# A change to a kernel

A Trainium2 kernel in raw Bass. Each change is traced through the code before it is run; then its result is given, and at the end why.

## The inputs

From the reference program:

~~~python
D_MODEL = 1024
BATCH = 1
SEQ = 256
DEPTH = 2
DEC_BATCH = 8
DEC_SEQ = 8
PAST_LEN = 1024
PAGE_SIZE = 128
H_A = 4
DK_A = 64
DV_A = 128
RET_CHUNK = 128
H_B = 4
DH_B = 64
DIL_PATTERNS = ((128, 1), (512, 4), (2048, 16))
WIN_MAX = 2048
H_C = 4
DQK_C = 32
DV_C = 64
H_X = 4
DH_X = D_MODEL // H_X
N_MEM = 256
D_FF = 2816
N_BUCKETS = 32
MAX_DISTANCE = 128
BLOCK = 128
ROPE_BASE = 10000.0
LN_EPS = 1e-5
RMS_EPS = 1e-6
NEG_INF = -1e30
DEEPNORM_ALPHA = (2 * DEPTH) ** 0.25
DEEPNORM_BETA = (8 * DEPTH) ** -0.25
IN_SPLITS = (H_A * DK_A, H_A * DK_A, H_A * DV_A, H_A * DV_A, H_B * DH_B, H_B * DH_B, H_B * DH_B, H_C * 2 * DQK_C, H_C * 2 * DQK_C, H_C * DV_C)
D_IN = sum(IN_SPLITS)
D_MIX = H_A * DV_A + H_B * DH_B + H_C * DV_C
kernel_name = "hybrid_ret_dilated_diff_step"
~~~

The reference program's inputs, by name, type and shape:

~~~text
x_prompt: float32 [1, 256, 1024]
x_sample: float32 [8, 8, 1024]
mem_prompt: float32 [1, 256, 1024]
cache_diff_k: float32 [80, 2, 128, 4, 64]
cache_diff_v: float32 [80, 2, 128, 4, 64]
cache_win_k: float32 [8, 2, 1024, 4, 64]
cache_win_v: float32 [8, 2, 1024, 4, 64]
state_ret: float32 [8, 2, 4, 64, 128]
cache_mem_k: float32 [8, 2, 256, 4, 256]
cache_mem_v: float32 [8, 2, 256, 4, 256]
page_table: int32 [8, 8]
w_in: float32 [2, 1024, 3072]
w_out: float32 [2, 1024, 1024]
diff_lambda: float32 [2, 4, 32]
diff_subln_g: float32 [2, 64]
rel_bias: float32 [32, 8]
w_xq: float32 [2, 1024, 1024]
w_xk: float32 [2, 1024, 1024]
w_xv: float32 [2, 1024, 1024]
w_xo: float32 [2, 1024, 1024]
ffn1_in: float32 [2, 1024, 5632]
ffn1_out: float32 [2, 2816, 1024]
ffn2_in: float32 [2, 1024, 5632]
ffn2_out: float32 [2, 2816, 1024]
ln_g: float32 [2, 4, 1024]
ln_b: float32 [2, 4, 1024]
~~~

## The kernel

This version passes the check below. Parts that the changes do not touch are left out, as marked.

~~~python
import math
from contextlib import ExitStack
import numpy as np
import concourse.bass as bass
from concourse import mybir
F32 = mybir.dt.float32
F32R = mybir.dt.float32r
I32 = mybir.dt.int32
ALU = mybir.AluOpType
ACT = mybir.ActivationFunctionType
AX = mybir.AxisListType
P = 128
D = 1024
KD = D // P
SEQ, DB, DT = 256, 8, 8
NS = DB * DT
T = SEQ + NS
L = 2
PAST, PAGE = 1024, 128
NPG = PAST // PAGE
F = 2816
NF = F // P
HX = 4
NH = 2 * HX
NBUCKET = 32
WK = 768
OFF = PAST + DT - 1
NU = 1288
ALPHA = (2 * L) ** 0.25
LN_EPS, RMS_EPS = 1e-5, 1e-6
NEG = -1e30
LOW = -3.0e38
XSCALE = 256.0 ** -0.5
RING = 4
SEGMENTS = [("w16", 22), ("w11", 16), ("w16", 32), ("w16", 22), ("w11", 16)]
SLOTS = sum(n for _, n in SEGMENTS)
POS_FFN1, POS_MIX, POS_FFN2 = 0, 38, 70
FFN_SLOTS = NF + 2 * KD
assert SLOTS % RING == 0
MIXER = [(k, i) for k in ("diff_dec", "win_dec", "win_pro", "diff_pro") for i in range(4)]
CROSS = [(k, i) for k in ("cross_dec", "cross_pro") for i in range(4)]
ITEMS = MIXER + CROSS
NI = len(ITEMS)
BATCHES = [3 if k == "diff_dec" else 1 for k, _ in ITEMS]
BEFORE = [sum(BATCHES[:i]) for i in range(NI)]
NB = sum(BATCHES)
DVE_STEPS = 79
CHUNK_DECAY = [float(np.float32(np.exp(DT * np.log1p(-2.0 ** (-5.0 - h))))) for h in range(HX)]
class Signal:
    def __init__(self, sem, per_layer, first=0):
        self.sem, self.per_layer, self.first = sem, per_layer, first
    def upto(self, layer, n):
        return layer * self.per_layer + (self.first + n)
def view(ap, dims):
    ap = ap[:]
    return bass.AP(ap.tensor, ap.offset, [list(ap.ap[0])] + [list(d) for d in dims])
def build(nc, a, o):
    ctx = ExitStack()
    with ctx:
        def sb(name, shape, dt=F32):
            return ctx.enter_context(nc.sbuf_tensor(name, shape, dt))
        def sem(name):
            return ctx.enter_context(nc.semaphore(name))
        def signal(name, per_layer, first=0):
            return Signal(sem(name), per_layer, first)
# ... lines 66 to 68 left out
        xT_at = nc.sbuf_base
        xT = sb("xT", [P, KD, T])
        yT = sb("yT", [P, KD, T])
        tok = sb("tok", [P, 3, 1024])
        hid_at = nc.sbuf_base
# ... lines 74 to 81 left out
        s_pro = sb("s_pro", [64, HX, P])
        bias_pro = sb("bias_pro", [P, NH, 256])
        bias_dd = sb("bias_dd", [P, PAST])
        bias_dn = sb("bias_dn", [P, 4, NS])
        bias_wd = sb("bias_wd", [64, WK])
        bias_wn = sb("bias_wn", [64, 4, NS])
        decay = sb("decay", [P, HX, 256])
        decay_s = sb("decay_s", [NS, HX, NS])
        qdec = sb("qdec", [P, HX, 4, NS])
        kmask = sb("kmask", [NS, HX, DB])
        kdec = sb("kdec", [P, 2, HX])
        cos = sb("cos", [P, 3, 32])
        sin = sb("sin", [P, 3, 32])
        ident = sb("ident", [P, P])
        heads_d = sb("heads_d", [P, 256])
        heads_w = sb("heads_w", [64, 256])
        token_d = sb("token_d", [P, 4, NS])
        token_w = sb("token_w", [64, 4, NS])
        gate = sb("gate", [P, 2, T])
        params = sb("params", [P, L, 130])
        cur = sb("cur", [P, 130])
        subg = sb("subg", [P, L, 64])
# ... lines 104 to 108 left out
        lnst = sb("lnst", [P, 3, 3])
        pt = sb("pt", [1, DB * NPG], I32)
        ps = ctx.enter_context(nc.psum_tensor("ps", [P, 8, 512], F32))
        def part(name, shape, at):
            return nc.alloc_sbuf_tensor_at(name, shape, F32R, offset=at)
        w_high = part("w_high", [P, 2, 2048], cache_at)
        w_low = part("w_low", [P, 2, 2048], cache_at + 2 * 2048 * 4)
        x_high = part("x_high", [P, KD, T], s_dec_at)
        x_low = part("x_low", [P, KD, T], xT_at)
        h_high = part("h_high", [P, NF, T], hid_at)
        h_low = part("h_low", [P, NF, T], fm_at)
        hflat = hid[:, :, :].rearrange("p a b -> p (a b)")
        def tmat(r0, r1, g, c, n):
            return hflat[r0:r1, 2048 * g + c:2048 * g + c + n]
# ... lines 123 to 139 left out
        kx = fm[:, :, :].rearrange("p a b -> p (a b)")[0:NS, 0:2048].rearrange("p (h g d) -> p h g d", h=HX, g=DB)
        sq = fm[:, :, :].rearrange("p a b -> p (a b)")[:, 0:768]
        own_d = [hflat[:, 6144 + 256 * n:6400 + 256 * n] for n in range(3)] + [gate[:, 0, 0:256]]
        own_w = [tflat[0:64, 2304 + 256 * n:2560 + 256 * n] for n in range(3)] + [gate[0:64, 1, 0:256]]
        qxT = fm[:, :, 0:256]
        onehot = hflat[0:NBUCKET, 0:NU]
        counts = hflat[0:NH, 1288:1288 + NU]
        brow = hflat[0:NH, 2576:2576 + NU]
        hank_d = hflat[0:32, 3864:3864 + 1032]
        hank_w = hflat[0:32, 4896:4896 + 1032]
        rel = hflat[0:NBUCKET, 5928:5936]
        selJ = hflat[:, 5936:6064]
        sel_d = hflat[0:32, 6064:6192]
        sel_w = hflat[0:32, 6192:6256]
        mask_d = hflat[:, 6256:6288].rearrange("p (g b) -> p g b", g=4)
        mask_w = hflat[0:64, 6288:6320].rearrange("p (g b) -> p g b", g=4)
        lamv = hflat[:, 6320:6320 + 256].rearrange("p (l v d) -> p l v d", l=L, v=4)
        lamt = hflat[:, 6576:6576 + 128]
        lconst = hflat[:, 6704:6704 + 8]
        hank = tflat[:, 0:2048].rearrange("p (h c) -> p h c", h=NH)
        w_ready = [signal(f"w_ready{i}", 16 * SLOTS // RING) for i in range(RING)]
        w_used = signal("w_used", SLOTS, RING)
        k_ready = [signal(f"k_ready{i}", 16 * (4 * NPG + 8)) for i in range(2)]
        v_ready = [signal(f"v_ready{i}", 16 * (4 * NPG + 8)) for i in range(2)]
        const_in = sem("const_in")
        hank_in = sem("hank_in")
        brow_out = sem("brow_out")
        set_pe, set_act, set_dve = sem("set_pe"), sem("set_act"), sem("set_dve")
        dve_step = signal("dve_step", DVE_STEPS)
        own_set = sem("own_set")
        cur_done = signal("cur_done", 1)
        a_psum = signal("a_psum", 2 * NF)
        silu_done = signal("silu_done", 2 * NF)
        hi_w = signal("hi_w", 2 * FFN_SLOTS)
        lo_w = signal("lo_w", 2 * FFN_SLOTS)
        hi_x = signal("hi_x", 8, 4)
        lo_x = signal("lo_x", 8)
        prod_done = signal("prod_done", 2 * NF)
        hi_h = signal("hi_h", 2 * NF)
        gate_done = signal("gate_done", 2 * NF, 2)
        out_psum = signal("out_psum", 8)
        res_done = signal("res_done", 32)
        tok_psum = signal("tok_psum", 8)
        var_done = signal("var_done", 4)
        sd_done = signal("sd_done", 4)
        par_done = signal("par_done", 4)
        norm_dve = signal("norm_dve", 4)
        norm_act = signal("norm_act", 4)
        xt_psum = signal("xt_psum", 32)
# ... lines 189 to 194 left out
        tm_dve = signal("tm_dve", 9)
# ... lines 196 to 219 left out
        y_done = signal("y_done", 1)
        y_psum = signal("y_psum", 6)
        y_act = signal("y_act", 6)
        mem_in = signal("mem_in", 16)
        mk_psum = signal("mk_psum", 4)
        mk_act = signal("mk_act", 8)
        mv_psum = signal("mv_psum", 2)
        mv_dve = signal("mv_dve", 4)
        qx_psum = signal("qx_psum", 4)
        qx_act = signal("qx_act", 8)
        qc_zero = signal("qc_zero", 1)
        out_prj = signal("out_prj", 32)
        out_st = signal("out_st", 32)
        out_mem = signal("out_mem", 32)
        out_x = sem("out_x")
        def banks(b, r0, r1, n):
            return view(ps[r0:r1, b, 0:1], [[1, n]])
        def layer_of(ap, l):
            return ap[bass.ds(l, 1)].rearrange("a p c -> (a p) c")
        passed = {e: sem(f"passed_{e}") for e in ("sp", "pe", "dve")}
        def wait_apart(eng, name, awaited, value):
            eng.wait_ge(awaited, value)
            eng.sem_inc(passed[name], 1)
        block = ctx.enter_context(nc.Block())
        CONSTS = [(xT[:], "x"), (decay[:], "decay"), (decay_s[:], "decay_s"), (qdec[:], "qdec"),
                  (kmask[:], "kmask"), (kdec[:], "kdec"), (cos[:], "cos"), (sin[:], "sin"), (ident[:], "ident"),
                  (onehot, "onehot"), (counts, "counts"), (rel, "rel_bias"), (selJ, "selJ"), (sel_d, "sel_d"),
                  (sel_w, "sel_w"), (mask_d, "mask_d"), (mask_w, "mask_w"), (lconst, "lconst"),
                  (heads_d[:], "heads_d"), (heads_w[:], "heads_w"), (token_d[:], "token_d"), (token_w[:], "token_w"),
                  (pt[:], "page_table"), (params[:, :, 0:128], "ln")]
        @block.sync
        def _(sp):
            for dst, name in CONSTS:
                sp.dma_start(dst, a[name]).then_inc(const_in, 16)
            for dst, name, n in ((lamv, "diff_lambda", L * 128), (subg, "diff_subln_g", L * 64)):
                sp.dma_start(view(dst, [[1, n]]), bass.AP(a[name].tensor, 0, [[0, P], [1, n]])).then_inc(const_in, 16)
            sp.wait_ge(set_dve, 1)
            sp.dma_start(a["brow"], brow).then_inc(brow_out, 16)
            sp.wait_ge(brow_out, 16)
            for h in range(NH):
                src = bass.AP(a["brow"].tensor, h * NU + OFF - 255, [[1, P], [1, 256]])
                sp.dma_start(hank[:, h, :], src).then_inc(hank_in, 16)
            for h in range(HX):
                for dst, h0 in ((hank_w, 0), (hank_d, HX)):
                    src = bass.AP(a["brow"].tensor, (h0 + h) * NU, [[1, DT], [1, 1032]])
                    sp.dma_start(dst[DT * h:DT * h + DT, :], src).then_inc(hank_in, 16)
            sp.wait_ge(const_in, 16 * (len(CONSTS) + 2))
            with sp.Fori(0, L) as l:
                def page_numbers(g):
                    return [nc.values_load_multi_w_load_instructions(
                        pt[0:1, bass.ds(g * (2 * NPG) + b2 * NPG, NPG)], [mybir.EngineType.SP],
                        min_val=0, max_val=a["dk"].shape[0] - 1,
                        skip_runtime_bounds_check_because="a page table holds numbers of pages of its cache")[1]
                        for b2 in range(2)]
                def pages(numbers, what, ready, slot0):
                    for b2 in range(2):
                        for pg in range(NPG):
                            src = a[what][bass.ds(numbers[b2][pg], 1), bass.ds(l, 1)].rearrange("a b p c -> (a b p) c")
                            sp.dma_start(cache[:, slot0 + b2, 256 * pg:256 * pg + 256], src).then_inc(ready[b2].sem, 16)
                def diff_keys(numbers, before):
                    if before:
                        wait_apart(sp, "sp", s_psum.sem, s_psum.upto(l, before))
                    pages(numbers, "dk", k_ready, 0)
                def diff_values(numbers, before):
                    if before:
                        wait_apart(sp, "sp", o_psum.sem, o_psum.upto(l, before))
                    pages(numbers, "dv", v_ready, 2)
                def pair(name, used, before, g, ready, slot0, n):
                    sp.wait_ge(used.sem, used.upto(l, before) + g)
                    for b2 in range(2):
                        src = a[name][bass.ds(l, 1), bass.ds(g * 2 + b2, 1)].rearrange("a b p c -> (a b p) c")
                        sp.dma_start(cache[:, slot0 + b2, 0:n], src).then_inc(ready[b2].sem, 16)
                def win_keys(g):
                    pair("wk", s_psum, 4, g, k_ready, 0, 2 * WK)
                def win_values(g):
                    pair("wv", o_psum, 4, g, v_ready, 2, 2 * WK)
                def cross_keys(g, before):
                    pair("ck", s_psum, before, g, k_ready, 0, 2048)
                def cross_values(g, before):
                    pair("cv", o_psum, before, g, v_ready, 2, 2048)
                def outputs_of_projections():
                    sp.wait_ge(fm_done.sem, fm_done.upto(l, 8))
                    sp.wait_ge(tm_dve.sem, tm_dve.upto(l, 9))
                    sp.dma_start(o["fm"][bass.ds(l, 1)].rearrange("a p c t -> (a p) c t"),
                                 view(fm[:, 2, 0:1], [[4 * T, 2], [1, 2 * T]])).then_inc(out_prj.sem, 16)
                    sp.dma_start(o["tm"][bass.ds(l, 1)].rearrange("a p g c -> (a p) g c"),
                                 view(tmat(0, P, 0, 1536, 1), [[2048, 3], [1, 512]])).then_inc(out_prj.sem, 16)
                numbers = [page_numbers(0)]
                wait_apart(sp, "sp", w_used.sem, w_used.upto(l, POS_FFN1 + FFN_SLOTS))
# ... lines 309 to 326 left out
                wait_apart(sp, "sp", st_act.sem, st_act.upto(l, 1))
# ... lines 328 to 332 left out
                sp.dma_start(memT, a["memT"]).then_inc(mem_in.sem, 16)
                cross_keys(1, len(MIXER))
                with sp.Fori(2, 4) as g:
                    cross_keys(g, len(MIXER))
                    cross_values(g - 1, len(MIXER))
                cross_values(3, len(MIXER))
                sp.wait_ge(mk_act.sem, mk_act.upto(l, 8))
                sp.dma_start(layer_of(o["mk"], l), view(mkT, [[1, 2048]])).then_inc(out_mem.sem, 16)
# ... lines 341 to 343 left out
            sp.wait_ge(x_dve.sem, x_dve.upto(L - 1, 16))
            sp.dma_start(o["x"], xT[:]).then_inc(out_x, 16)
            sp.wait_ge(out_prj.sem, out_prj.upto(L - 1, 32))
            sp.wait_ge(out_mem.sem, out_mem.upto(L - 1, 32))
# ... lines 348 to 350 left out
        def _(pool):
            with pool.Fori(0, L) as l:
                def load(name, r, at, idx):
                    n = a[name].shape[2]
                    pool.wait_ge(w_used.sem, w_used.upto(l, 1 - RING) + at)
                    pool.dma_start(ring[:, r, 0:n],
                                   a[name][bass.ds(l * (a[name].shape[0] // L) + idx, 1)].rearrange("a p c -> (a p) c")
                                   ).then_inc(w_ready[r].sem, 16)
                pos, index = 0, {"w16": 0, "w11": 0}
                for name, count in SEGMENTS:
                    whole = count // RING * RING
                    with pool.Fori(0, whole // RING) as turn:
                        i = turn * RING
                        for j in range(RING):
                            load(name, (pos + j) % RING, i + (pos + j), i + (index[name] + j))
                    for j in range(whole, count):
                        load(name, (pos + j) % RING, pos + j, index[name] + j)
                    pos += count
                    index[name] += count
        @block.tensor
        def _(pe):
            mm = nc.tensor.matmul
            def tr(out, in_):
                return nc.tensor.transpose(out, in_, ident[0:in_.shape[0], 0:in_.shape[0]])
            pe.sem_inc(w_used.sem, RING)
            pe.wait_ge(const_in, 16 * (len(CONSTS) + 2))
            for i in range(3):
                w = min(512, NU - 512 * i)
                last = mm(ps[0:NH, i, 0:w], rel, onehot[:, 512 * i:512 * i + w], start=True, stop=True)
            last.then_inc(set_pe, 1)
            pe.wait_ge(hank_in, 16 * (NH + 2 * HX))
            for h in range(NH):
                last = mm(ps[:, 3 + h // 2, 256 * (h % 2):256 * (h % 2) + 256], selJ, hank[:, h, :],
                          start=True, stop=True)
            last.then_inc(set_pe, 1)
            mm(ps[:, 0, :], sel_d, hank_d[:, 0:512], start=True, stop=True)
            mm(ps[:, 1, :], sel_d, hank_d[:, 512:1024], start=True, stop=True)
            mm(ps[:, 2, 0:DT], sel_d, hank_d[:, 1024:1032], start=True, stop=True).then_inc(set_pe, 1)
            pe.wait_ge(set_dve, 4)
            mm(ps[0:64, 0, 0:256], sel_w, hank_w[:, 0:512].rearrange("p (a c) -> p a c", c=16)[:, :, 0:8],
               start=True, stop=True)
            mm(ps[0:64, 1, :], sel_w, hank_w[:, 512:1024], start=True, stop=True)
            mm(ps[0:64, 2, 0:DT], sel_w, hank_w[:, 1024:1032], start=True, stop=True).then_inc(set_pe, 1)
            pe.wait_ge(set_dve, 5)
            with pe.Fori(0, L) as l:
                def slot(pos, add=0):
                    r = w_ready[pos % RING]
                    pe.wait_ge(r.sem, r.upto(l, 16 * (pos // RING + 1)) + add)
                    return ring[:, pos % RING, :]
                def x_ready(u):
                    pe.wait_ge(x_dve.sem, x_dve.upto(l, 4 * u))
                    wait_apart(pe, "pe", x_act.sem, x_act.upto(l, 4 * u))
                def split_product(out, r, tile, high, low, first, last):
                    w = slice(tile * P, (tile + 1) * P)
                    mm(out, w_high[:, r, w], high, start=first, stop=False)
                    mm(out, w_high[:, r, w], low, start=False, stop=False)
                    return mm(out, w_low[:, r, w], high, start=False, stop=last)
                def ffn_in(u):
                    wait_apart(pe, "pe", lo_x.sem, lo_x.upto(l, 4 * (u + 1)))
                    def chunk(j, i):
                        pe.wait_ge(lo_w.sem, lo_w.upto(l, FFN_SLOTS * u + j + 1) + i)
                        pe.wait_ge(gate_done.sem, gate_done.upto(l, NF * u + j - 1) + i)
                        for half, done in ((0, a_psum), (1, w_used)):
                            for k in range(KD):
                                last = split_product(ps[:, 2 * (j % 2) + half, 0:T], j % 2, half * KD + k,
                                                     x_high[:, k, :], x_low[:, k, :], k == 0, k == KD - 1)
                            last.then_inc(done.sem, 1)
                    whole = NF // RING * RING
# ... lines 419 to 425 left out
                def back_to_tokens(u, m):
                    pe.wait_ge(res_done.sem, res_done.upto(l, 8 * u + m + 1))
                    for g in range(3):
                        w = min(P, T - P * g)
                        last = tr(ps[0:w, 2 + 2 * g + m // 4, P * (m % 4):P * (m % 4) + P], yT[:, m, P * g:P * g + w])
                    if m % 4 == 3:
                        last.then_inc(tok_psum.sem, 1)
                def project_ffn(u, f):
# ... lines 434 to 445 left out
                    back_to_tokens(u, KD - 1)
                def chunks(pos0, src, n, free, even):
                    for m in range(KD):
                        if m % 2 == 0:
                            w = slot(pos0 + m // 2)
                        free(m)
                        for k in range(KD):
                            last = mm(ps[:, m % 2, 0:n], w[:, ((m % 2) * KD + k) * P:((m % 2) * KD + k + 1) * P],
                                      src[:, k, :], start=(k == 0), stop=(k == KD - 1))
                        last.then_inc((w_used if m % 2 else even).sem, 1)
                        yield m
                def project(u, pos0):
                    def free(m):
                        if m >= 2:
                            pe.wait_ge(res_done.sem, res_done.upto(l, 8 * u + m - 1))
                    for m in chunks(pos0, xT, T, free, out_psum):
                        if m:
                            back_to_tokens(u, m - 1)
                    back_to_tokens(u, KD - 1)
                def back_to_features(u):
                    pe.wait_ge(norm_dve.sem, norm_dve.upto(l, u + 1))
                    pe.wait_ge(norm_act.sem, norm_act.upto(l, u + 1))
                    for m in range(KD):
                        if m >= 2:
                            x = x_dve if m % 2 else x_act
                            pe.wait_ge(x.sem, x.upto(l, 4 * u + m // 2))
                        for g in range(3):
                            w = min(P, T - P * g)
                            last = tr(ps[:, m % 2, P * g:P * g + w], tok[0:w, g, P * m:P * m + P])
                        last.then_inc(xt_psum.sem, 1)
                def projections():
                    def free(m):
                        if m >= 2:
                            pe.wait_ge(fm_done.sem, fm_done.upto(l, m - 1))
                    for _ in chunks(POS_MIX, xT, T, free, fm_psum):
                        pass
                    for n in range(4):
                        for g in range(3):
# ... lines 484 to 491 left out
                            for k in range(KD):
                                if g == 0 and k % 4 == 0:
                                    slot(POS_MIX + 4 + 2 * n + k // 4)
                                last = mm(ps[0:w, 2 + i % 2, :], xT[:, k, P * g:P * g + w],
                                          ring[:, (POS_MIX + 4 + 2 * n + k // 4) % RING, 512 * (k % 4):512 * (k % 4) + 512],
                                          start=(k == 0), stop=(k == KD - 1))
# ... lines 498 to 503 left out
                    def free(m):
                        if m >= 2:
                            pe.wait_ge(mk_act.sem, mk_act.upto(l, m - 1))
# ... lines 507 to 525 left out
                def cache_in(ready, s, b2):
                    r = ready[b2]
                    pe.wait_ge(r.sem, r.upto(l, 16 * (NPG * min(s + 1, 4) + max(s - 3, 0))))
# ... lines 529 to 647 left out
                def attention(first, end):
                    scores(first, first)
                    for i in range(first, end):
                        if i + 1 < end:
                            scores(i + 1, first)
                        transposes(i, first)
                        values(i, first)
                def retention():
                    pe.wait_ge(o_done.sem, o_done.upto(l, len(MIXER)))
                    for b, at in ((0, 0), (1, 256)):
                        for c in range(2):
# ... lines 659 to 661 left out
                    for h in range(HX):
                        for r in (0, 64):
                            last = mm(ps[r:r + 64, 2, 64 * h:64 * h + 64], tmat(0, NS, 2, 64 * h, 64), ident[0:NS, 0:NS],
                                      start=True, stop=True)
                    last.then_inc(rt_psum.sem, 1)
                    for h in range(HX):
                        last = mm(ps[0:64, 3, 64 * h:64 * h + 64], tmat(0, NS, 2, 256 + 64 * h, 64), ident[0:NS, 0:NS],
                                  start=True, stop=True)
                    last.then_inc(rt_psum.sem, 1)
                    pe.wait_ge(rt_act.sem, rt_act.upto(l, 2))
                    def head_scores(h):
                        r = 64 * (h % 2)
                        q, k = qTp[r:r + 64, h // 2, :], kTp[r:r + 64, h // 2, :]
                        if h >= 2:
                            pe.wait_ge(ra_done.sem, ra_done.upto(l, h - 1))
                        mm(ps[:, 4 + h % 2, 0:256], k[:, 0:128], q, start=True, stop=True)
                        mm(ps[:, 4 + h % 2, 256:384], k[:, 128:256], q[:, 128:256], start=True, stop=True)\
                            .then_inc(ra_psum.sem, 1)
# ... lines 680 to 740 left out
                pe.wait_ge(q_built.sem, q_built.upto(l, 1))
                attention(0, len(MIXER))
                retention()
                project(1, POS_MIX + 12)
                memory()
                back_to_features(1)
                x_ready(2)
                def free(m):
                    if m >= 2:
                        pe.wait_ge(qx_act.sem, qx_act.upto(l, m - 1))
                for _ in chunks(POS_MIX + 24, xT, T, free, qx_psum):
                    pass
                pe.wait_ge(qx_act.sem, qx_act.upto(l, 8))
                attention(len(MIXER), NI)
                pe.wait_ge(o_done.sem, o_done.upto(l, NI))
                project(2, POS_MIX + 28)
                back_to_features(2)
                ffn_in(1)
                project_ffn(3, 1)
                back_to_features(3)
        @block.scalar
        def _(act):
            fn = nc.scalar.activation
            act.sem_inc(x_act.sem, 1)
            act.wait_ge(set_dve, 2)
            fn(small[:, 4:8], small[:, 0:4], ACT.Exp).then_inc(set_act, 1)
            act.wait_ge(const_in, 16 * (len(CONSTS) + 2))
            fn(x_high[:], xT[:], ACT.Copy).then_inc(hi_x.sem, 4)
            with act.Fori(0, L) as l:
                def high_weights(f, s, add=0):
                    pos = (POS_FFN1, POS_FFN2)[f] + s
                    n = 2048 if s < NF else 11 * P
                    r = w_ready[pos % RING]
                    act.wait_ge(r.sem, r.upto(l, 16 * (pos // RING + 1)) + 4 * add)
                    if s >= 2:
                        act.wait_ge(w_used.sem, w_used.upto(l, pos - 1) + add)
                    fn(w_high[:, pos % 2, 0:n], ring[:, pos % RING, 0:n], ACT.Copy).then_inc(hi_w.sem, 1)
                high_weights(0, 0)
                high_weights(0, 1)
                act.wait_ge(cur_done.sem, cur_done.upto(l, 1))
                def ffn_gate(u):
                    def chunk(j, i):
                        act.wait_ge(a_psum.sem, a_psum.upto(l, NF * u + j + 1) + i)
                        fn(gate[:, j % 2, :], ps[:, 2 * (j % 2), 0:T], ACT.Silu).then_inc(silu_done.sem, 1)
                        high_weights(u, j + 2, i)
                    whole = NF // RING * RING
                    with act.Fori(0, whole // RING) as turn:
                        i = turn * RING
                        for j in range(RING):
                            chunk(j, i)
                    for j in range(whole, NF):
                        chunk(j, 0)
                    for s in range(NF + 2, FFN_SLOTS):
                        high_weights(u, s)
                def high_x(u, pair):
                    act.wait_ge(x_act.sem, x_act.upto(l, 4 * u + pair + 1))
                    act.wait_ge(x_dve.sem, x_dve.upto(l, 4 * u + pair + 1))
                    c = slice(2 * pair, 2 * pair + 2)
                    fn(x_high[:, c, :], xT[:, c, :], ACT.Copy).then_inc(hi_x.sem, 1)
                def norm(u, fill=None):
                    act.wait_ge(var_done.sem, var_done.upto(l, u + 1))
                    fn(lnst[:, :, 1], lnst[:, :, 0], ACT.Sqrt).then_inc(sd_done.sem, 1)
                    act.wait_ge(par_done.sem, par_done.upto(l, u + 1))
                    fn(tok[:, 1, :], banks(4, 0, P, 1024), ACT.Identity, bias=lnst[:, 1, 2:3],
                       scale=lnst[:, 1, 1:2]).then_inc(norm_act.sem, 1)
                    if fill:
# ... lines 807 to 809 left out
                    for m in range(0, KD, 2):
                        act.wait_ge(xt_psum.sem, xt_psum.upto(l, 8 * u + m + 1))
                        fn(xT[:, m, :], ps[:, 0, 0:T], ACT.Identity, bias=cur[:, 64 + 8 * u + m:65 + 8 * u + m], scale=cur[:, 8 * u + m:8 * u + m + 1]
                           ).then_inc(x_act.sem, 1)
                        if u >= 2 and m:
# ... lines 815 to 817 left out
                def mk_copies():
                    for m in range(KD):
                        if m % 2:
                            act.wait_ge(w_used.sem, w_used.upto(l, POS_MIX + 16 + m // 2 + 1))
                        else:
                            act.wait_ge(mk_psum.sem, mk_psum.upto(l, m // 2 + 1))
                        fn(mkT[:, m, :], ps[:, m % 2, 0:256], ACT.Copy).then_inc(mk_act.sem, 1)
                def exponentials(i):
                    kind, n = ITEMS[i]
# ... lines 827 to 832 left out
                    for j, (r0, r1, at, w) in enumerate(parts):
                        cross = kind[:5] == "cross"
                        src = banks(b0, r0, r1, 512)[:, at:at + w] if cross else p[r0:r1, at:at + w]
                        last = fn(p[r0:r1, at:at + w], src, ACT.Exp, bias=st[r0:r1, 4 + j:5 + j],
                                  scale=XSCALE if cross else 1.0, accum_out=st[r0:r1, 8 + j:9 + j])
                    last.then_inc(e_done.sem, 1)
                def copies(i):
                    kind, n = ITEMS[i]
                    t = pT[i % 2]
                    for b in range(BATCHES[i]):
                        act.wait_ge(t_psum.sem, t_psum.upto(l, BEFORE[i] + b + 1))
                        if kind == "diff_dec":
                            last = (fn(t[:, 512 * b:512 * b + 512], ps[:, 6, :], ACT.Copy) if b < 2 else
                                    fn(t[0:NS, 1024:1152], ps[0:NS, 6, 0:P], ACT.Copy))
                        elif kind == "win_dec":
                            fn(t[:, 0:384], ps[:, 6, 0:384], ACT.Copy)
                            last = fn(t[0:NS, 384:448], ps[0:NS, 6, 384:448], ACT.Copy)
                        else:
                            w = {"cross_dec": 128, "cross_pro": 512}.get(kind, 384)
                            last = fn(t[:, 0:w], ps[:, 6, 0:w], ACT.Copy)
                        last.then_inc(t_done.sem, 1)
                def attention(first, end):
                    exponentials(first)
                    for i in range(first, end):
                        copies(i)
                        if i + 1 < end:
                            exponentials(i + 1)
                ffn_gate(0)
                norm(0)
                for m in range(8):
# ... lines 863 to 866 left out
                    scale = {0: 64 ** -0.5, 2: 32 ** -0.5}.get(m // 2, 1.0)
                    fn(fm[:, m, :], ps[:, m % 2, 0:T], ACT.Copy, scale=scale).then_inc(fm_done.sem, 1)
                for g in range(3):
                    if g < 2:
# ... lines 871 to 873 left out
                    w = min(P, T - P * g)
                    fn(tmat(0, w, g, 1024, 512), ps[0:w, 2 + (6 + g) % 2, :], ACT.Silu).then_inc(tm_act.sem, 1)
                attention(0, len(MIXER))
                for b, dst, scale in ((0, qTp, 1.0), (1, kTp, 0.125)):
                    act.wait_ge(rt_psum.sem, rt_psum.upto(l, b + 1))
                    fn(view(dst, [[1, 512]]), ps[:, b, :], ACT.Copy, scale=scale).then_inc(rt_act.sem, 1)
                for g, bank in ((0, 6), (1, 7), (2, 3)):
                    act.wait_ge(ro_psum.sem, ro_psum.upto(l, 1 if g < 2 else 2))
                    w = min(P, T - P * g)
                    for h in range(HX):
                        last = fn(ytok[0:w, g, P * h:P * h + P], ps[0:w, bank, P * h:P * h + P], ACT.Square,
                                  accum_out=small[0:w, 12 + 4 * g + h:13 + 4 * g + h])
                last.then_inc(rsq_done.sem, 1)
                act.wait_ge(st_psum.sem, st_psum.upto(l, 1))
                fn(view(s_pro, [[1, 512]]), ps[0:64, 0, :], ACT.Copy).then_inc(st_act.sem, 1)
                act.wait_ge(rss_done.sem, rss_done.upto(l, 1))
                fn(small[:, 24:48], small[:, 0:24], ACT.Sqrt).then_inc(rsd_done.sem, 1)
                for i, c in enumerate((0, 1, 2, 3, 6, 7)):
                    act.wait_ge(y_psum.sem, y_psum.upto(l, i + 1))
                    fn(xT[:, c, :], ps[:, i % 2, 0:T], ACT.Copy).then_inc(y_act.sem, 1)
                norm(1, mk_copies)
                act.wait_ge(qc_zero.sem, qc_zero.upto(l, 1))
                for m in range(KD):
                    if m % 2:
                        act.wait_ge(w_used.sem, w_used.upto(l, POS_MIX + 24 + m // 2 + 1))
                    else:
                        act.wait_ge(qx_psum.sem, qx_psum.upto(l, m // 2 + 1))
                    fn(qxT[:, m, :], ps[:, m % 2, 0:SEQ], ACT.Copy)
                    fn(qc[:, m, :, DT * (m // 2):DT * (m // 2) + DT],
                       ps[:, m % 2, SEQ:T].rearrange("p (b t) -> p b t", b=DB), ACT.Copy).then_inc(qx_act.sem, 1)
                attention(len(MIXER), NI)
                high_weights(1, 0)
                high_weights(1, 1)
                norm(2)
                ffn_gate(1)
                norm(3)
        @block.vector
        def _(dve):
            V = nc.vector
            dve.sem_inc(x_dve.sem, 1)
            dve.sem_inc(gate_done.sem, 2)
            own = [0]
            def own_step(ins):
                own[0] += 1
                ins.then_inc(own_set, 1)
                dve.wait_ge(own_set, own[0])
            V.memset(qd[:], 0.0)
            V.memset(qw[:], 0.0)
            V.memset(small[:], 1.0)
            V.memset(lnst[:], 1.0)
            V.memset(tok[:, 2, :], 0.0)
            V.memset(mean_var[:], 1.0)
            dve.wait_ge(const_in, 16 * (len(CONSTS) + 2))
            V.tensor_scalar(yT[:], xT[:], ALPHA, None, ALU.mult)
            dve.wait_ge(set_pe, 1)
            V.tensor_tensor(brow, banks(0, 0, NH, NU), counts, ALU.add).then_inc(set_dve, 1)
            lv = lamv[:, :, :, :]
            own_step(V.tensor_tensor(lamt.rearrange("p (l v d) -> p l v d", l=L, v=2), lv[:, :, 0::2, :], lv[:, :, 1::2, :],
                                     ALU.mult))
            V.tensor_reduce(small[:, 0:4], lamt.rearrange("p (a d) -> p a d", d=32), AX.X, ALU.add).then_inc(set_dve, 1)
            dve.wait_ge(set_pe, 2)
            V.tensor_copy(view(bias_pro[:, 0, 0:1], [[1, 2048]]), banks(3, 0, P, 2048)).then_inc(set_dve, 1)
            dve.wait_ge(set_pe, 3)
            V.tensor_copy(bias_dd[:], banks(0, 0, P, PAST))
            V.tensor_tensor(view(bias_dn[:, 0, 0:1], [[DT, 32], [1, DT]]), view(ps[:, 2, 0:1], [[0, 32], [1, DT]]),
                            view(mask_d[:, 0, 0:1], [[1, 32], [0, DT]]), ALU.add).then_inc(set_dve, 1)
            dve.wait_ge(set_pe, 4)
            V.tensor_copy(bias_wd[:, 0:256], ps[0:64, 0, 0:256])
            V.tensor_copy(bias_wd[:, 256:768], ps[0:64, 1, :])
            V.tensor_tensor(view(bias_wn[:, 0, 0:1], [[DT, 32], [1, DT]]), view(ps[0:64, 2, 0:1], [[0, 32], [1, DT]]),
                            view(mask_w[:, 0, 0:1], [[1, 32], [0, DT]]), ALU.add).then_inc(set_dve, 1)
            dve.wait_ge(set_act, 1)
            for i in range(L):
                own_step(V.tensor_tensor(params[:, i, 128:129], small[:, 5 + 2 * i:6 + 2 * i], small[:, 4 + 2 * i:5 + 2 * i],
                                         ALU.subtract))
                own_step(V.tensor_tensor(params[:, i, 128:129], params[:, i, 128:129], lconst[:, i:i + 1], ALU.subtract))
                V.scalar_tensor_tensor(params[:, i, 129:130], lconst[:, 5:6], params[:, i, 128:129], lconst[:, 4:5],
                                       ALU.mult, ALU.add)
                own_step(V.tensor_scalar(subg[:, i, :], subg[:, i, :], lconst[:, 2 + i:3 + i], None, ALU.mult))
            with dve.Fori(0, L) as l:
                step = [0]
                def link(ins, alone=False):
                    step[0] += 1
                    ins.then_inc(dve_step.sem, 1)
                    if alone:
                        wait_apart(dve, "dve", dve_step.sem, dve_step.upto(l, step[0]))
                    else:
                        dve.wait_ge(dve_step.sem, dve_step.upto(l, step[0]))
                V.tensor_copy(cur[:], params[:, bass.ds(l, 1), :].rearrange("p a c -> p (a c)"))
                V.tensor_copy(curg[:], subg[:, bass.ds(l, 1), :].rearrange("p a c -> p (a c)")).then_inc(cur_done.sem, 1)
                wait_apart(dve, "dve", cur_done.sem, cur_done.upto(l, 1))
                neglam, sign = cur[:, 128:129], cur[:, 129:130]
                def low_weights(f, s, add=0):
                    pos = (POS_FFN1, POS_FFN2)[f] + s
                    n = 2048 if s < NF else 11 * P
                    dve.wait_ge(hi_w.sem, hi_w.upto(l, FFN_SLOTS * f + s + 1) + add)
                    V.tensor_tensor(w_low[:, pos % 2, 0:n], ring[:, pos % RING, 0:n],
                                    w_high[:, pos % 2, 0:n].bitcast(F32), ALU.subtract).then_inc(lo_w.sem, 1)
                def low_x(f, pair):
                    dve.wait_ge(hi_x.sem, hi_x.upto(l, 4 * (f - 1) + pair + 1))
                    c = slice(2 * pair, 2 * pair + 2)
                    V.tensor_tensor(x_low[:, c, :], xT[:, c, :], x_high[:, c, :].bitcast(F32), ALU.subtract)\
                        .then_inc(lo_x.sem, 1)
                def ffn_gate(u, pos0):
                    def chunk(j, i):
                        dve.wait_ge(silu_done.sem, silu_done.upto(l, NF * u + j + 1) + i)
                        dve.wait_ge(w_used.sem, w_used.upto(l, pos0 + j + 1) + i)
                        h, c = gate[:, j % 2:j % 2 + 1, :], bass.ds(i + j, 1)
                        V.tensor_tensor(h, h, ps[:, 2 * (j % 2) + 1:2 * (j % 2) + 2, 0:T], ALU.mult).then_inc(prod_done.sem, 1)
                        dve.wait_ge(prod_done.sem, prod_done.upto(l, NF * u + j + 1) + i)
                        V.tensor_copy(h_high[:, c, :], h).then_inc(hi_h.sem, 1)
                        dve.wait_ge(hi_h.sem, hi_h.upto(l, NF * u + j + 1) + i)
                        V.tensor_tensor(h_low[:, c, :], h, h_high[:, c, :].bitcast(F32), ALU.subtract)\
                            .then_inc(gate_done.sem, 1)
                        low_weights(u, j + 2, i)
# ... lines 989 to 995 left out
                def statistics(half):
                    for g in range(3):
                        w = min(P, T - P * g)
                        last = V.bn_stats(bn[0:w, g, half, :], ps[0:w, 2 + 2 * g + half, :])
                    return last
                def norm(u, scale, ready, fill=None, after=None):
                    for m in range(KD):
                        ready(m)
                        V.scalar_tensor_tensor(yT[:, m, :], ps[:, m % 2, 0:T], scale, yT[:, m, :], ALU.mult, ALU.add)\
                            .then_inc(res_done.sem, 1)
                        if after:
# ... lines 1007 to 1028 left out
                    for m in range(1, KD, 2):
                        dve.wait_ge(xt_psum.sem, xt_psum.upto(l, 8 * u + m + 1))
                        V.tensor_scalar(xT[:, m, :], ps[:, 1, 0:T], cur[:, 8 * u + m:8 * u + m + 1],
                                        cur[:, 64 + 8 * u + m:65 + 8 * u + m], ALU.mult, ALU.add).then_inc(x_dve.sem, 1)
                        if m > 1:
                            residual(u, m // 2 - 1)
                    residual(u, 3)
                def residual(u, pair):
                    dve.wait_ge(x_dve.sem, x_dve.upto(l, 4 * u + pair + 1))
                    dve.wait_ge(x_act.sem, x_act.upto(l, 4 * u + pair + 1))
                    c = slice(2 * pair, 2 * pair + 2)
                    V.tensor_scalar(yT[:, c, :], xT[:, c, :], ALPHA, None, ALU.mult)
                    if u == 2:
                        low_x(1, pair)
                def ffn_out(f):
                    def ready(m):
                        if m < KD - 1:
                            low_weights(f, NF + 2 * m + 2)
                        dve.wait_ge(w_used.sem, w_used.upto(l, (POS_FFN1, POS_FFN2)[f] + NF + 2 * m + 2))
                    def after(m):
                        if m < KD - 1:
                            low_weights(f, NF + 2 * m + 3)
                    return ready, after
                def square_out(u, pos0):
                    def ready(m):
                        if m % 2:
                            dve.wait_ge(w_used.sem, w_used.upto(l, pos0 + m // 2 + 1))
                        else:
                            dve.wait_ge(out_psum.sem, out_psum.upto(l, 4 * (u - 1) + m // 2 + 1))
                    return ready
                def token_major(n):
                    for g in range(3):
                        if g < 2:
                            dve.wait_ge(tm_psum.sem, tm_psum.upto(l, 2 * n + g + 1))
                        else:
                            dve.wait_ge(w_used.sem, w_used.upto(l, POS_MIX + 4 + 2 * n + 2))
                        w = min(P, T - P * g)
                        V.tensor_copy(tmat(0, w, g, 512 * n, 512), ps[0:w, 2 + (3 * n + g) % 2, :]).then_inc(tm_dve.sem, 1)
                def rotate():
                    dve.wait_ge(tm_dve.sem, tm_dve.upto(l, 3))
                    def bc(t, g):
                        return view(t[:, g, 0:1], [[0, 8], [1, 32]])
                    def half(g, i):
                        return view(tmat(0, P, g, 32 * i, 1), [[64, 8], [1, 32]])
                    for g in range(3):
                        for i, (x, t) in enumerate(((0, cos), (1, sin), (0, sin), (1, cos))):
                            last = V.tensor_tensor(rp[i][:, g, :, :], half(g, x), bc(t, g), ALU.mult)
                    link(last)
# ... lines 1077 to 1094 left out
                def maxima(i):
# ... lines 1096 to 1099 left out
                    else:
                        dve.wait_ge(s_psum.sem, s_psum.upto(l, i + 1))
                    def add_max(r1, at, w, src, bias, j):
                        return V.tensor_tensor_reduce(out=p[0:r1, at:at + w], in0=src, in1=bias, scale=1.0, scalar=LOW,
                                                      op0=ALU.add, op1=ALU.max, accum_out=st[0:r1, j:j + 1])
# ... lines 1105 to 1164 left out
                def attention(first, end):
                    maxima(first)
                    normalise(first)
                    for i in range(first, end):
                        if i + 1 < end:
                            maxima(i + 1)
                        outputs(i)
                        if i + 1 < end:
                            normalise(i + 1)
                def retention():
# ... lines 1175 to 1178 left out
                    V.tensor_tensor(kx[:, :, :, :], view(tmat(0, NS, 2, 256, 1), [[64, HX], [0, DB], [1, 64]]),
                                    view(kmask[:, 0, 0:1], [[DB, HX], [1, DB], [0, 64]]), ALU.mult).then_inc(k_decayed.sem, 1)
                    dve.wait_ge(rt_psum.sem, rt_psum.upto(l, 3))
                    V.tensor_copy(view(qTs, [[1, 256]]), ps[0:64, 2, 0:256])
# ... lines 1183 to 1223 left out
                def mv_copies():
                    for n in range(2):
                        for g in range(2):
                            if g == 0:
                                dve.wait_ge(mv_psum.sem, mv_psum.upto(l, n + 1))
                            else:
                                dve.wait_ge(w_used.sem, w_used.upto(l, POS_MIX + 20 + 2 * n + 2))
                            V.tensor_copy(mvt[:, g, 512 * n:512 * n + 512], ps[:, g, :]).then_inc(mv_dve.sem, 1)
# ... lines 1232 to 1260 left out
    sel_d, sel_w = np.zeros((32, P), f), np.zeros((32, 64), f)
# ... lines 1262 to 1293 left out
    rel = i[None] - j[:, None]
    c["decay"] = np.where(rel[:, None] >= 0, np.exp(lg[None, :, None] * np.maximum(rel, 0)[:, None]), 0).astype(f)
    s = np.arange(NS)
    rel = s[None] - s[:, None]
# ... lines 1298 to 1321 left out
def kernel(**inputs):
# ... lines 1323 to 1326 left out
    def rows_of_features(t):
        return t.T.reshape(KD, P, -1).transpose(1, 0, 2)
# ... lines 1329 to 1333 left out
    ln = [x[k].reshape(L, 4, KD, P).transpose(3, 0, 1, 2).reshape(P, L, 32) for k in ("ln_g", "ln_b")]
    a["ln"] = np.concatenate([ln[0], np.zeros_like(ln[0]), ln[1], np.zeros_like(ln[1])], 2)
    def stationary(w, cols):
        w = w[:, cols]
        n = w.shape[1] // P
        return w.reshape(KD, P, n, P).transpose(1, 2, 0, 3).reshape(P, n // 2, 2048).transpose(1, 0, 2)
    def moving(w, cols):
        w = w[:, cols]
        n = w.shape[1] // 512
        return w.reshape(2, 4, P, n, 512).transpose(3, 0, 2, 1, 4).reshape(2 * n, P, 2048)
    def gate_value(w):
        return w.reshape(KD, P, 2, NF, P).transpose(3, 1, 2, 0, 4).reshape(NF, P, 2048)
    def down(w):
        return w.reshape(2, 11, P, KD, P).transpose(3, 0, 2, 1, 4).reshape(16, P, 1408)
# ... lines 1348 to 1368 left out
    ins = {k: nc.dram_tensor(f"in_{k}", v.shape, mybir.dt.from_np(v.dtype), kind="ExternalInput").ap()
           for k, v in a.items()}
    ins["brow"] = nc.dram_tensor("bias_rows", [NH, NU], F32, kind="Internal").ap()
    shapes = {"x": [P, KD, T], "fm": [L, P, 2, 2 * T], "tm": [L, P, 3, 512], "s_pro": [L, 64, 512],
              "s_dec": [L, P, 2048], "mk": [L, P, 2048], "mv": [L, P, 2048]}
    outs = {k: nc.dram_tensor(f"out_{k}", s, F32, kind="ExternalOutput").ap() for k, s in shapes.items()}
# ... lines 1375 to 1381 left out
    def prompt(t):
        return t[None, :, :SEQ].reshape(1, L, SEQ, HX, 64)
    def decode(t):
        return t[:, SEQ:].reshape(L, DB, DT, HX, 64).transpose(1, 0, 2, 3, 4)
# ... lines 1386 to 1393 left out
~~~

## The check

Each version is built for the chip and then run in the instruction-level simulator with its race detector on. The run must end, and the outputs must be finite and agree with the reference within bounds. A version can fail by a data race, a semaphore race, a deadlock, NaN or inf, wrong values, a read of memory that it has not written, or a refusal by the build. The simulator fills memory that was never written with NaN and refuses most reads of bytes that still belong to an earlier tile. The race detector takes semaphore waits and drains, with what follows from them, as order. Queue order serves between TensorE's matmuls and transposes, except in the row-tile case below; on another engine it does not order a compute instruction's write after an earlier compute instruction's read, whatever the distance. It also counts as data races, when nothing orders them, two engines on one PSUM bank and 32-partition quadrant, reads included; two matmuls from different row tiles of one tiling mode into one bank and quadrant; and two Pool instructions in which different Q7 cores both read or both write the same 16 partitions, the cores being counted from each operand's start partition. A wait on an engine's compute instruction covers its earlier compute instructions. Most reads of SBUF or PSUM bytes last written under another tensor's name are refused, padding included.

## Change 1, to the kernel above

~~~diff
--- before.py
+++ after.py
@@ -161,6 +161,9 @@
         w_used = signal("w_used", SLOTS, RING)
         k_ready = [signal(f"k_ready{i}", 16 * (4 * NPG + 8)) for i in range(2)]
         v_ready = [signal(f"v_ready{i}", 16 * (4 * NPG + 8)) for i in range(2)]
+        bias_in = sem("bias_in")
+        x_in = sem("x_in")
+        small_in = sem("small_in")
         const_in = sem("const_in")
         hank_in = sem("hank_in")
         brow_out = sem("brow_out")
@@ -241,29 +244,32 @@
             eng.wait_ge(awaited, value)
             eng.sem_inc(passed[name], 1)
         block = ctx.enter_context(nc.Block())
-        CONSTS = [(xT[:], "x"), (decay[:], "decay"), (decay_s[:], "decay_s"), (qdec[:], "qdec"),
-                  (kmask[:], "kmask"), (kdec[:], "kdec"), (cos[:], "cos"), (sin[:], "sin"), (ident[:], "ident"),
-                  (onehot, "onehot"), (counts, "counts"), (rel, "rel_bias"), (selJ, "selJ"), (sel_d, "sel_d"),
-                  (sel_w, "sel_w"), (mask_d, "mask_d"), (mask_w, "mask_w"), (lconst, "lconst"),
+        BIAS = [(rel, "rel_bias"), (onehot, "onehot"), (counts, "counts")]
+        SMALL = [(selJ, "selJ"), (sel_d, "sel_d"), (sel_w, "sel_w"), (mask_d, "mask_d"), (mask_w, "mask_w"),
+                 (lconst, "lconst"), (ident[:], "ident"), (params[:, :, 0:128], "ln")]
+        CONSTS = [(decay[:], "decay"), (decay_s[:], "decay_s"), (qdec[:], "qdec"),
+                  (kmask[:], "kmask"), (kdec[:], "kdec"), (cos[:], "cos"), (sin[:], "sin"),
                   (heads_d[:], "heads_d"), (heads_w[:], "heads_w"), (token_d[:], "token_d"), (token_w[:], "token_w"),
-                  (pt[:], "page_table"), (params[:, :, 0:128], "ln")]
+                  (pt[:], "page_table")]
         @block.sync
         def _(sp):
-            for dst, name in CONSTS:
-                sp.dma_start(dst, a[name]).then_inc(const_in, 16)
+            for dst, name in BIAS:
+                sp.dma_start(dst, a[name]).then_inc(bias_in, 16)
+            sp.dma_start(xT[:], a["x"]).then_inc(x_in, 16)
             for dst, name, n in ((lamv, "diff_lambda", L * 128), (subg, "diff_subln_g", L * 64)):
-                sp.dma_start(view(dst, [[1, n]]), bass.AP(a[name].tensor, 0, [[0, P], [1, n]])).then_inc(const_in, 16)
+                sp.dma_start(view(dst, [[1, n]]), bass.AP(a[name].tensor, 0, [[0, P], [1, n]])).then_inc(small_in, 16)
+            for dst, name in SMALL:
+                sp.dma_start(dst, a[name]).then_inc(small_in, 16)
             sp.wait_ge(set_dve, 1)
             sp.dma_start(a["brow"], brow).then_inc(brow_out, 16)
             sp.wait_ge(brow_out, 16)
-            for h in range(NH):
-                src = bass.AP(a["brow"].tensor, h * NU + OFF - 255, [[1, P], [1, 256]])
-                sp.dma_start(hank[:, h, :], src).then_inc(hank_in, 16)
-            for h in range(HX):
-                for dst, h0 in ((hank_w, 0), (hank_d, HX)):
-                    src = bass.AP(a["brow"].tensor, (h0 + h) * NU, [[1, DT], [1, 1032]])
-                    sp.dma_start(dst[DT * h:DT * h + DT, :], src).then_inc(hank_in, 16)
-            sp.wait_ge(const_in, 16 * (len(CONSTS) + 2))
+            sp.dma_start(hank[:, :, :], bass.AP(a["brow"].tensor, OFF - 255, [[1, P], [NU, NH], [1, 256]])).then_inc(hank_in, 16)
+            for dst, h0 in ((hank_d, HX), (hank_w, 0)):
+                src = bass.AP(a["brow"].tensor, h0 * NU, [[NU, HX], [1, DT], [1, 1032]])
+                sp.dma_start(dst, src).then_inc(hank_in, 16)
+            for dst, name in CONSTS:
+                sp.dma_start(dst, a[name]).then_inc(const_in, 16)
+            sp.wait_ge(const_in, 16 * len(CONSTS))
             with sp.Fori(0, L) as l:
                 def page_numbers(g):
                     return [nc.values_load_multi_w_load_instructions(
@@ -373,12 +379,13 @@
             def tr(out, in_):
                 return nc.tensor.transpose(out, in_, ident[0:in_.shape[0], 0:in_.shape[0]])
             pe.sem_inc(w_used.sem, RING)
-            pe.wait_ge(const_in, 16 * (len(CONSTS) + 2))
+            pe.wait_ge(bias_in, 16 * len(BIAS))
             for i in range(3):
                 w = min(512, NU - 512 * i)
                 last = mm(ps[0:NH, i, 0:w], rel, onehot[:, 512 * i:512 * i + w], start=True, stop=True)
             last.then_inc(set_pe, 1)
-            pe.wait_ge(hank_in, 16 * (NH + 2 * HX))
+            pe.wait_ge(small_in, 16 * (len(SMALL) + 2))
+            pe.wait_ge(hank_in, 16 * 3)
             for h in range(NH):
                 last = mm(ps[:, 3 + h // 2, 256 * (h % 2):256 * (h % 2) + 256], selJ, hank[:, h, :],
                           start=True, stop=True)
@@ -762,10 +769,10 @@
         def _(act):
             fn = nc.scalar.activation
             act.sem_inc(x_act.sem, 1)
+            act.wait_ge(x_in, 16)
+            fn(x_high[:], xT[:], ACT.Copy).then_inc(hi_x.sem, 4)
             act.wait_ge(set_dve, 2)
             fn(small[:, 4:8], small[:, 0:4], ACT.Exp).then_inc(set_act, 1)
-            act.wait_ge(const_in, 16 * (len(CONSTS) + 2))
-            fn(x_high[:], xT[:], ACT.Copy).then_inc(hi_x.sem, 4)
             with act.Fori(0, L) as l:
                 def high_weights(f, s, add=0):
                     pos = (POS_FFN1, POS_FFN2)[f] + s
@@ -923,10 +930,12 @@
             V.memset(lnst[:], 1.0)
             V.memset(tok[:, 2, :], 0.0)
             V.memset(mean_var[:], 1.0)
-            dve.wait_ge(const_in, 16 * (len(CONSTS) + 2))
-            V.tensor_scalar(yT[:], xT[:], ALPHA, None, ALU.mult)
+            dve.wait_ge(bias_in, 16 * len(BIAS))
             dve.wait_ge(set_pe, 1)
             V.tensor_tensor(brow, banks(0, 0, NH, NU), counts, ALU.add).then_inc(set_dve, 1)
+            dve.wait_ge(x_in, 16)
+            V.tensor_scalar(yT[:], xT[:], ALPHA, None, ALU.mult)
+            dve.wait_ge(small_in, 16 * (len(SMALL) + 2))
             lv = lamv[:, :, :, :]
             own_step(V.tensor_tensor(lamt.rearrange("p (l v d) -> p l v d", l=L, v=2), lv[:, :, 0::2, :], lv[:, :, 1::2, :],
                                      ALU.mult))
~~~

### Trace

1. Hunks in order.
- Semaphores: adds `bias_in`, `x_in`, `small_in`.
- Lists and SP: `CONSTS` is split into `BIAS` (3), `x` alone, `SMALL` (8) and a 12-entry `CONSTS`. The 16 hankel DMAs become 3. The 12 `CONSTS` DMAs move after them.
- PE: the wait on `const_in` becomes `bias_in` 48, then `small_in` and `hank_in` 48.
- ACT: the `x_high` copy moves before the Exp and waits `x_in` 16. Its `const_in` wait goes.
- DVE: the `const_in` wait becomes `bias_in`, `x_in` and `small_in`. The `yT` scaling moves after the `brow` add.

2. Counts. `SMALL` has selJ, sel_d, sel_w, mask_d, mask_w, lconst, ident, ln: 8, plus lamv and subg, so 10 DMAs and 160. The waits ask `16 * (len(SMALL) + 2)` = 160. `BIAS` gives 48 against 48, `x_in` 16 against 16, `hank_in` 1 + 2 = 3 DMAs, 48 against 48. `CONSTS` is decay, decay_s, qdec, kmask, kdec, cos, sin, heads_d, heads_w, token_d, token_w, pt: 12, so 192 against SP's `16 * len(CONSTS)`. Every wait asks the full sum, which is the only value the Trainium skill's DMA page accepts as "all landed".

3. Does the setup deadlock? PE waits `bias_in`, multiplies into banks 0 to 2 and raises `set_pe` to 1. DVE waits 1, adds `counts`, raises `set_dve` to 1. SP waits 1, stores `brow`, waits `brow_out` 16, loads the hankel rows. PE then has `hank_in` 48. SP needs nothing from PE in between, and the small DMAs were issued before `sp.wait_ge(set_dve, 1)`. The chain runs through.

4. PSUM in setup. DVE reads banks 0 to 2 for `brow`. PE next writes banks 3 + h // 2, that is 3 to 6, and then banks 0 to 2 with `sel_d`. Are those writes after DVE's read? `set_dve` 1 lets SP store, and `hank_in` follows from that store, so `pe.wait_ge(hank_in, 16 * 3)` closes it.

5. Merged hankel DMAs. For `hank`, destination [128, 8, 256] meets source `[[1, P], [NU, NH], [1, 256]]`; element (p, h, c) is h*1288 + 1031 - 255 + p + c, as before. The largest is 7*1288 + 776 + 127 + 255 = 10174, below 10304. For `hank_d` the source is `[[NU, HX], [1, DT], [1, 1032]]` from 4*1288: row 8h + t reads (4 + h)*1288 + t, matching the old per-head copies. The destination is [32, 1032] and the source 4 x 8 x 1032: 33024 elements each, walked in the same order. The destination's partition stays in dim 0. Whether the builder accepts the differing ranks is not shown by any printed line; it remains a small risk of refusal.

6. Moved ACT copy. It reads `xT` after `x_in` and writes `x_high` at `s_dec_at`, of 8*320*4 = 10240 bytes. No printed setup instruction reads `x_high` first, and `low_x` waits `hi_x`. The Exp still waits `set_dve` 2, raised by the reduce that writes `small[:, 0:4]`.

7. Moved DVE `yT` scaling. `x_low` lies at `xT_at`, so a later DVE write to it must follow this read. The `own_step` after the scaling waits `own_set` 1, and that wait covers earlier DVE instructions. The write-after-read is closed. `lamv`, `subg`, `mask_d`, `lconst` and `params` are read after `small_in` 160.

8. PE's other constants in the printed lines: `rel` and `onehot` follow `bias_in`; `selJ`, `sel_d`, `sel_w` and `ident` follow `small_in`. These are closed before the layer loop's first `tr`.

9. The removed `const_in` waits. Before, PE, ACT and DVE each waited for every constant. After, only `sp.wait_ge(const_in, 16 * len(CONSTS))` remains. Who reads the twelve buffers? `rotate` on DVE prints `((0, cos), (1, sin), (0, sin), (1, cos))` in a `tensor_tensor` with `bc(t, g)`. The wait before it is `tm_dve` upto 3, DVE's own copies.

10. Is `const_in` carried to that read some other way? Backwards in layer 0: `tm_dve` comes from `tm_psum` and `w_used`, raised by PE; PE's projections wait `x_dve`, `x_act` and `w_ready`. `w_ready` comes from pool DMAs that wait only `w_used`. FFN 1 hangs on `hi_w`, `lo_w`, `hi_x`, `gate_done`: ACT and DVE. None of these passes SP after its `const_in` wait. `hank_in` does pass SP, but its three DMAs were issued before the `CONSTS` DMAs, so it says nothing of them.

11. Does SP publish the wait later? After it, SP's cache DMAs raise `k_ready`, which PE takes in `cache_in` for scores. Those DMAs come after `wait_apart(sp, "sp", w_used.sem, ...POS_FFN1 + FFN_SLOTS)`. Whatever DVE does after the first `s_psum` is thereby ordered, so `decay`, `kmask` and `kdec` in `retention` close: it stands after attention, and `kmask` is read there. Reads before attention do not get that order.

12. Which reads come before? PE has `pe.wait_ge(q_built.sem, q_built.upto(l, 1))` before `attention(0, len(MIXER))`, so the queries are spread before any score. The body of `spread_queries` is left out, as is the call order of `rotate`. Whether `spread_queries` reads `heads_d`, `heads_w`, `token_d` or `token_w` (`heads_d` [128, 256], `token_d` [128, 4, 64]) is not visible. `rotate` waiting only for the first three `tm_dve` suggests a place among the projections. In either case layer 0 reads a constant that a DMA wrote without an order.

13. Does elapsed time help? FFN 1 lasts far longer than twelve loads, so values would be right in practice. The race detector counts only semaphores and drains, so the pair (DMA write of `cos` or `sin`, DVE read) still stands as unordered. No hunk adds another `const_in` wait.

14. Weighing. Counts, setup order and moved copies hold. The first fault is the DVE read of late constants in layer 0 with no path from `const_in`; it depends on no timing but on the left-out call order. Rank mismatch in the hankel DMAs is a lesser possibility of refusal. The forecast is a data race.

Verdict before the run: it fails with a data race (chance of passing: 13 in 100).

### Result

The version failed with a data race.

~~~text
RaceCondition: Single-core race (core 0)
READ(cos) without proper synchronization with prior op WRITE(cos) that updates const_in to 96, but this READ only waited on const_in >= 0. The prior op is SDMA packets on HWDGE queue of SP (qSPDynamicHW) engines 0,1,2,3,4,5,6,7,8,9,10,11,12,13,14,15 (#23 on engine 0).
Prior Instruction I-83 :  SP DMACopy out=[dt.float32@cos_set:[[96, 128], [1, 96]]] in=[dt.float32@in_cos_set:[[96, 128], [1, 96]]] queue=qSPDynamicHW mode=Copy oob_is_err=True cce_op=AluOpType.bypass single_packet=False ant_dge_precooked=True  update:S[const_in]+=16
Current Instruction I-6646 : DVE TensorTensor wait:S[tm_dve]>=R[DVE_tmp_6643] out=[dt.float32@tok_set:[[3072, 128], [1, 256]]] in=[dt.float32@hid_set:[[7040, 128], [64, 8], [1, 32]], dt.float32@cos_set:[[96, 128], [0, 8], [1, 32]]] op=AluOpType.mult 
~~~

## Trying a fix

Step 9 names this fault: `cos` is the sixth `CONSTS` DMA, hence `const_in` 96, and the DVE TensorTensor in `rotate` waits only on `tm_dve`. One wait before DVE's layer loop also covers `sin` and any left-out reads of the other constants.

~~~diff
--- before.py
+++ after.py
@@ -960,4 +960,5 @@
                                        ALU.mult, ALU.add)
                 own_step(V.tensor_scalar(subg[:, i, :], subg[:, i, :], lconst[:, 2 + i:3 + i], None, ALU.mult))
+            dve.wait_ge(const_in, 16 * len(CONSTS))
             with dve.Fori(0, L) as l:
                 step = [0]
~~~

Twelve DMAs raise `const_in` to 192, so the wait asks the full count and no later increment exists. SP issues them after `hank_in`'s DMAs, which need only `set_dve` 1, so no cycle arises. PE and ACT take the order through `lo_w` and `cur_done`. The chain of setup waits stays as changed. The remaining risk is a second race in a part left out, or a fault in the later layers; both look small. Chance of passing: 92 in 100.

The patched version passed the check.

The run confirms that one full-count wait on DVE closes the reported race and that no second fault shows; the patched version was not run on a chip. It cures the fault. It gives up overlap: DVE's FFN 1 work now follows all twelve loads too. A full-count wait in `rotate`, before its reads, would cover `cos`, `sin` and every later DVE read of the other constants; reads ordered before it would stay open, and the left-out lines hide whether there are any. "which need only `set_dve` 1" is false: SP also waits `brow_out` 16, raised by its own store.

## Why change 1 failed

A wait orders only the engine that makes it and what later waits on that engine's signals; SP's wait on `const_in` gives DVE nothing before a signal passes it on. Before the change, `dve.wait_ge(const_in, 16 * (len(CONSTS) + 2))` stood ahead of the vector program's first read of loaded data and covered every constant.

On a chip the order is missing too: the Trainium skill's DMA page makes the full semaphore count the sign that data landed. FFN 1 runs before the read, so stale tables are improbable; not run.

The trace in hindsight. Steps 9 and 10 decided it: removed waits, then no path from `const_in` to `rotate`. The counts hold on recount: 160, 48, 192, 10174, 33024, 10240. One phrase is false: step 13, "The race detector counts only semaphores and drains"; it also accepts queue order between TensorE's matmuls and transposes, except across row tiles of one tiling mode in one bank and quadrant, which does not help DVE. Step 10's "None of these passes SP" partly rested on left-out lines; the message bears it out for `cos`. Step 11 rested on left-out scores and SP lines, and step 12 guessed the place of `rotate` and the readers of `heads_d` and `token_d`, which the message leaves open, and it names a `spread_queries` that no printed line shows. Step 5's doubt about differing ranks is settled: the build accepted the merged hankel loads, and the patched version keeps them.

To carry over. When waits on a shared load semaphore are removed, or the semaphore is split, list the readers on each engine of every buffer that it covered and find the wait that carries the buffer's present semaphore to each first read; a wait on the issuing engine orders no other engine unless a later signal passes it on.
